# A change to a kernel

A Trainium2 kernel in raw Bass. Each change is traced through the code before it is run; then its result is given, and at the end why.

## The inputs

From the reference program:

~~~python
D_MODEL = 2048
BATCH = 1
SEQ = 256
DEPTH = 2
HEAD_DIM = 128
D_MIX = D_MODEL
N_HEADS_A = 10
N_HEADS_B = 6
N_HEADS_C = 8
N_HEADS_D = 8
IDX_HEADS = 16
IDX_DIM = 64
TOPK_MAX = 256
DILATED = ((128, 1), (512, 4), (2048, 16))
BLOCK = 128
ROPE_THETA = 10000.0
EPS = 1e-6
A_Q = N_HEADS_A * HEAD_DIM
IDX_Q = IDX_HEADS * IDX_DIM
B_W = N_HEADS_B * HEAD_DIM
C_W = N_HEADS_C * HEAD_DIM
D_W = N_HEADS_D * HEAD_DIM
SPLIT0 = (A_Q, HEAD_DIM, HEAD_DIM, IDX_Q, IDX_DIM, IDX_HEADS, B_W, B_W, B_W, D_MIX)
SPLIT1 = (C_W, C_W, C_W, D_W, D_W, D_W, N_HEADS_D, D_MIX)
IN0 = sum(SPLIT0)
IN1 = sum(SPLIT1)
F32 = jnp.float32
DEPTH_2 = 1
MIX_WIDTH = D_MODEL
NSA_HEADS = 8
NSA_KV_HEADS = 2
HEAD_DIM_2 = MIX_WIDTH // 2 // NSA_HEADS
NSA_WIDTH = NSA_HEADS * HEAD_DIM_2
GQA_GROUP = NSA_HEADS // NSA_KV_HEADS
KV_WIDTH = NSA_KV_HEADS * HEAD_DIM_2
ROPE_DIM = HEAD_DIM_2 // 4
ROPE_THETA_2 = 500000.0
CMP_LEN = 32
CMP_STRIDE = 16
CMP_HIDDEN = 2 * HEAD_DIM_2
SEL_LEN = 64
N_GATES = 3
def setup_inputs(seed=0):
    out = dict(first_inputs(seed))
    for name, value in second_inputs(seed + 1).items():
        if name != "x":
            out[name + "_2"] = value
    return out
def setup_inputs(seed=0):
    import zlib
    import numpy as np
    out = dict(_drawn_inputs(seed))
    spreads = {}
    factors = {'norm0': 3.512,
     'norm1': 4.839,
     'ff1_pre_g_2': 4.094,
     'ff1_post_g_2': 5.879,
     'mix_pre_g_2': 3.349,
     'mix_post_g_2': 13.265,
     'cmp_pos_k_2': 6.599,
     'nsa_gate_b_2': 46.309,
     'rg_b_a_2': 54.633,
     'rg_b_i_2': 40.988,
     'attn_out_g_2': 26.37,
     'rec_out_g_2': 26.669,
     'ff2_pre_g_2': 22.841,
     'ff2_post_g_2': 36.728,
     'ple_pre_g_2': 34.367,
     'ple_post_g_2': 25.248,
     'cmp_pos_v_2': 5.906,
     'conv_b_2': 4.946}
    for name, (base, spread) in spreads.items():
        noise = np.random.default_rng([zlib.crc32(name.encode()), seed]).standard_normal(out[name].shape)
        drawn = base * np.exp(spread * noise) if base else spread * noise
        out[name] = __import__('jax').numpy.asarray(drawn.astype(out[name].dtype))
    for name, factor in factors.items():
        out[name] = (out[name] * factor).astype(out[name].dtype)
    return out
~~~

## The kernel

This version passes the check below. Parts that the changes do not touch are left out, as marked.

~~~python
from contextlib import ExitStack
import numpy as np
import concourse.bass as bass
from concourse import mybir
F32 = mybir.dt.float32
F32R = mybir.dt.float32r
I32 = mybir.dt.int32
ACT = mybir.ActivationFunctionType
ALU = mybir.AluOpType
AX_X = mybir.AxisListType.X
P = 128
SEQ = 256
# ... lines 13 to 17 left out
UNIT = UC * BW
RAW = 4
# ... lines 20 to 65 left out
def build(nc, t):
    blocks, units_of, block_of = [], {}, {}
    def plan(w, c0, widths, chunks=KC):
        first = len(blocks)
        for width in widths:
# ... lines 71 to 95 left out
    L1_QKV = plan(t["w_in1"], 0, [BW] * 6)
    L1_FORGET = plan(t["w_in1"], FL, [BW])
    L1_REST = plan(t["w_in1"], 6 * BW, [BW] * 6)
    L1_GATE = plan(t["w_in1"], FL + BW, [BW] * 2 + [260, 260])
# ... lines 100 to 105 left out
    MIX_TOGETHER = in_turn([(t["w_in_2"], ZG + 352, 348, quarter(range(0, KC, UC))), (None, 0, 0, [None] * 4),
# ... lines 107 to 109 left out
    CMP = (MIX_TOGETHER + 1, MIX_TOGETHER + 3)
# ... lines 111 to 129 left out
    pair_of, drains_before, drains = {}, {}, [0, 0]
    for b in range(len(blocks)):
        if b not in (FF1, FF2):
            pair_of[b] = sum(drains) % 2
            drains_before[b] = drains[pair_of[b]]
            drains[pair_of[b]] += 1
# ... lines 136 to 142 left out
    with ExitStack() as ctx:
        def sb(name, shape, dt=F32):
            return ctx.enter_context(nc.sbuf_tensor(name, shape, dt))
        def sem(name):
            return ctx.enter_context(nc.semaphore(name))
        res = sb("res", [P, NT, D])
        with nc.sbuf_tensor("w_lo", [P, RAW, UNIT], F32R) as w_lo:
            pass
# ... lines 151 to 154 left out
        ident = sb("ident", [P, P])
        ones = sb("ones", [P, P])
        causal = sb("causal", [P, 3 * P])
        other_mask = sb("other_mask", [P, 3 * P])
        upto = sb("upto", [P, NT, SEQ])
# ... lines 160 to 163 left out
        cmp_ok = sb("cmp_ok", [P, 8 * NT * NCMP])
        position = sb("position", [P, 16], I32)[:, 0:NT]
# ... lines 166 to 175 stand in the diff
            pass
        with ExitStack() as forget_space:
# ... lines 178 to 183 stand in the diff
        z0 = z[:, 0:2 * W0].rearrange("p (t n) -> p t n", t=NT)
        z1 = z[:, 0:2 * W1].rearrange("p (t n) -> p t n", t=NT)
# ... lines 186 to 230 left out
        out_gain = z[:, W2 + ZX:W2 + ZX + D]
        out_part = z[:, 9264:9264 + NT * BW].rearrange("p (t n) -> p t n", t=NT)
# ... lines 233 to 240 stand in the diff
        turn_a, turn_b = (forget_rest[:, m, :] for m in range(2))
        cmp_vs = r0[:, 1024:2048]
# ... lines 243 to 259 left out
        drained = [sem("even_drained"), sem("odd_drained")]
# ... lines 261 to 287 left out
        block = ctx.enter_context(nc.Block())
        made = {n: sem(n) for n in (
# ... lines 290 to 296 stand in the diff
            "part_kept", "part_added", "ple_gated", "last_gate_tile", "last_gate_tanh", "outputs_weighted", "const_made")}
        drain_kind = {}
        gate_no = {}
        for b in range(len(blocks)):
            if b < L0_GATE or (L1_QKV <= b < L1_GATE and b != L1_FORGET) or (MIX_COMPRESSED <= b < OUT_PART and b not in CMP):
                drain_kind[b] = "copy"
            elif b == OUT_PART:
                drain_kind[b] = "part"
            elif b in KEPT:
                drain_kind[b] = "kept"
            elif MIX_OUT <= b < PROJ_AT_MIX:
                drain_kind[b] = "output"
            elif b < L0_OUT or b == L1_FORGET or L1_GATE <= b < L1_OUT:
                gate_no[b] = len(gate_no) + 1
                drain_kind[b] = "gate"
# ... lines 312 to 318 stand in the diff
            _, _, c0, width, _ = blocks[b]
            if b < L0_OUT:
                return z0[:, :, c0:c0 + width]
            if L1_QKV <= b < L1_OUT:
# ... lines 323 to 334 left out
        def summed(b):
            return ps[:, 2 * pair_of[b]:2 * pair_of[b] + 2, 0:blocks[b][3]]
# ... lines 337 to 345 left out
            for n in range(2 * pairs, count):
                body(n, n // 2, n % 2)
# ... lines 348 to 353 stand in the diff
            return (7, 4, 5, 6)[s]
        def landed_part(tile, u, j):
            b, place = block_of[u] if isinstance(u, int) else (FF1, 0)
            chunk = blocks[b][4][place]
# ... lines 358 to 364 left out
        def drained_before(b, pair):
            return sum(1 for x in pair_of if x < b and pair_of[x] == pair)
        def all_drained(eng, b):
            for pair in range(2):
                eng.wait_ge(drained[pair], drained_before(b, pair))
# ... lines 370 to 382 left out
        beside = [1, 0] * 8 + [3] + [4] * 3 + [3] * 3 + [4] + [2] * 6 + [3] + [1]
# ... lines 384 to 406 left out
        def _(sp):
# ... lines 408 to 431 left out
            def load_units(u0, u1):
                for u in range(u0, u1):
                    b, place = block_of[u]
# ... lines 435 to 477 left out
            sp.dma_start(other_mask[:], t["strict"]).then_inc(strict_landed, 16)
# ... lines 479 to 544 left out
        def _(pe):
            at = [0]
            def unit(u, j, k0, n, width, bank, first, last, x=(x_hi, x_lo), half=None, low=None, mid=None):
                hi = w_hi[:, j, :].rearrange("p (k n) -> p k n", k=UC)
                lo = w_lo[:, j, :].rearrange("p (k n) -> p k n", k=UC)
# ... lines 550 to 573 left out
            def unit_by_tile(u, j, k0, n, width, bank, first, last, x=(x_hi, x_lo), before=None, mid=None, low=None,
                             signal=False):
                pe.wait_ge(parts_ready, u + 1)
                hi = w_hi[:, j, :].rearrange("p (k n) -> p k n", k=UC)
                lo = w_lo[:, j, :].rearrange("p (k n) -> p k n", k=UC)
# ... lines 579 to 596 left out
            def advance(n, x=(x_hi, x_lo), low=None, mid=None):
                for _ in range(n):
                    u = at[0]
                    b, place = block_of[u]
                    _, _, _, width, units = blocks[b]
                    if place == 0 and drains_before[b]:
                        pe.wait_ge(drained[pair_of[b]], drains_before[b])
                    unit(u, u % RAW, *units[place], width, 2 * pair_of[b], place == 0, place == len(units) - 1, x,
                         low=low, mid=mid)
                    at[0] += 1
            def advance_half(half):
                u = at[0]
                b, place = block_of[u]
                _, _, _, width, units = blocks[b]
                if half == 0 and place == 0 and drains_before[b]:
                    pe.wait_ge(drained[pair_of[b]], drains_before[b])
                unit(u, u % RAW, *units[place], width, 2 * pair_of[b], place == 0, place == len(units) - 1, half=half)
                at[0] += half
            def advance_by_tile(x=(x_hi, x_lo), before=None, mid=None, low=None, signal=False):
                u = at[0]
                b, place = block_of[u]
                _, _, _, width, units = blocks[b]
                if place == 0 and drains_before[b]:
                    pe.wait_ge(drained[pair_of[b]], drains_before[b])
# ... lines 621 to 623 left out
            def run(b, count):
                u, _, _, width, units = blocks[b]
                def body(n, i, r):
                    pair = pair_of[b + r]
                    pe.wait_ge(drained[pair], i + drains_before[b + r])
# ... lines 629 to 700 left out
            def turn_qk(n):
# ... lines 702 to 704 left out
                for m, c0 in enumerate((q,) if keys_kept(n) else (q, k)):
                    for tt in range(NT):
                        i = nc.tensor.transpose(ps[:, 7, (2 * m + tt) * P:(2 * m + tt + 1) * P],
                                                zz[:, tt, c0:c0 + HD], ident[:])
                i.then_inc(qk_turned, 1)
            def logits(n):
                kind = jobs[n][4]
# ... lines 712 to 715 left out
                forget = kind == "forget"
# ... lines 717 to 719 left out
                if forget:
                    if n == 24:
                        pe.wait_ge(made["forget_ready"], 1)
                    i = nc.tensor.matmul(ps[:, 4, 0:3 * P], forget_pick[:, n - 24:n - 23].to_broadcast([P, P]),
                                         forget_parts[:], start=False, stop=True, skip_group_check=True)
                if kind == "window":
                    g = mixer_head(n) // 4
                    for tt in range(NT):
                        i = nc.tensor.matmul(ps[:, 4, 384 + 16 * tt:384 + 16 * tt + NCMP], qT[:, tt * P:(tt + 1) * P],
# ... lines 729 to 737 stand in the diff
                if n:
                    pe.wait_ge(probs_copied, n)
                for c in range(3):
                    i = nc.tensor.transpose(ps[:, 5, c * P:(c + 1) * P], prob[:, n % 2, c * P:(c + 1) * P], ident[:])
                i.then_inc(probs_turned, 1)
            def mix(n):
                zz, _, _, vv, _ = jobs[n]
                if n == 24:
                    all_drained(pe, L1_GATE)
# ... lines 747 to 753 left out
            def turn_y(layer, g):
# ... lines 755 to 757 left out
                if g == 0:
                    b = OUT_OF[layer]
                    pe.wait_ge(drained[pair_of[b]], drains_before[b])
# ... lines 761 to 774 left out
            def next_y(layer):
                place = block_of[at[0]][1]
                s = turned_before[f"y{layer}"] + 2 * (place + 1)
                pe.wait_ge(st_hi if place else st_done, s)
# ... lines 779 to 786 left out
            def turn_compressed():
                pe.wait_ge(drained[pair_of[OUT_PART]], drains_before[OUT_PART] + 1)
# ... lines 789 to 826 left out
            def heads(n0, n1):
                for n in range(n0, n1):
                    if n + 1 < n1:
                        if n + 1 == 24:
                            all_drained(pe, L1_REST + 4)
                        turn_qk(n + 1)
                    if n == 11:
# ... lines 834 to 839 stand in the diff
                        advance(1)
                    else:
# ... lines 842 to 848 stand in the diff
                        advance(2)
                    elif 24 <= n < 31:
                        advance(beside[n] - 1)
# ... lines 852 to 911 left out
            def residual_ready(s):
                b = L0_OUT + s // 2
                pe.wait_ge(drained[pair_of[b]], drains_before[b] + 1)
# ... lines 915 to 917 left out
            all_drained(pe, L1_FORGET - 1)
            turn_qk(16)
            advance(1)
            all_drained(pe, L1_FORGET)
# ... lines 922 to 926 left out
            def first_gate_unit(b):
                def unit_of(g, low, before=None, mid=None):
                    if g == 0 and not before:
                        pe.wait_ge(drained[1], drained_before(b, 1))
                    u = first_unit[b] + g
                    if before:
                        if g == 0:
                            staged_tile = before
                            def before(tt):
                                if tt == 0:
                                    pe.wait_ge(made["outputs_weighted"], 1)
                                else:
                                    pe.wait_ge(drained[1], drained_before(b, 1))
# ... lines 940 to 998 left out
            def until(u):
                while at[0] < u:
                    b, place = block_of[at[0]]
                    if b not in CMP:
                        advance(1)
                        continue
                    m = CMP.index(b)
                    j = at[0] % RAW
                    if place == 0:
                        pe.wait_ge(made["cmp_lo"], m + 1)
# ... lines 1009 to 1022 stand in the diff
                for b in range(LB):
                    for tt in range(NT):
                        i = nc.tensor.transpose(ps[:, 4 + b // 2, (b % 2) * SEQ + tt * P:(b % 2) * SEQ + (tt + 1) * P],
                                                z2[:, tt, c0 + b * P:c0 + (b + 1) * P], ident[:])
# ... lines 1027 to 1035 left out
            for m, c0 in enumerate((ZKC, ZVC)):
                for g in range(2):
                    for tt in range(NT):
                        i = nc.tensor.transpose(ps[:, 4 + m, g * SEQ + tt * P:g * SEQ + (tt + 1) * P],
                                                z2[:, tt, c0 + g * HD:c0 + (g + 1) * HD], ident[:])
                i.then_inc(made["cmp_turned"], 1)
            until(end_unit[MIX_TOGETHER + 2] + 1)
            all_drained(pe, CMP[1])
            pe.wait_ge(made["cmp_summed"], 2)
# ... lines 1045 to 1054 left out
            until(first_unit[MIX_Q] + 2)
            pe.wait_ge(made["rec_y_gelu"], 1)
            recurrent_gate(1, "rec_i_product")
# ... lines 1058 to 1067 stand in the diff
            pe.wait_ge(cmp_landed, 32)
            for k in range(2):
                nc.tensor.matmul(ps[:, 7, 0:32], cmp_w2[:, 0, k, :], cmp_hidT[:, 32 * k:32 * k + 32],
# ... lines 1071 to 1074 left out
            i.then_inc(made["cmp_kv_made"], 1)
# ... lines 1076 to 1110 left out
            def product_of_tile(u, x, tt):
                b, place = block_of[u]
# ... lines 1113 to 1117 left out
                hi, lo = (w[:, j, :].rearrange("p (k n) -> p k n", k=UC) for w in (w_hi, w_lo))
# ... lines 1119 to 1128 left out
            pe.wait_ge(drained[pair_of[PROJ_LAST]], drains_before[PROJ_LAST])
# ... lines 1130 to 1133 left out
        def _(act):
            act.dma_start(ident[:], t["ident"]).then_inc(ident_landed, 16)
# ... lines 1136 to 1139 left out
            tails, sums = [0], [0]
# ... lines 1141 to 1145 left out
            def split_hi(u, j):
                act.wait_ge(raw_landed[j], u * 4 + (16 - 4 * j))
                nc.scalar.activation(landed_part(w_hi, u, j), landed_part(raw, u, j), ACT.Copy).then_inc(hi_ready, 1)
            def first_hi(k0, k1, u=0):
                for k in range(k0, k1):
# ... lines 1151 to 1154 left out
                    nc.scalar.activation(first_part(w_hi, k, u), first_part(raw, k, u), ACT.Copy).then_inc(
# ... lines 1156 to 1162 left out
            def drain(b):
                kind = drain_kind[b]
                if kind == "residual":
                    act.wait_ge(drained[pair_of[b]], drains_before[b] + 1)
# ... lines 1167 to 1172 left out
                if kind == "copy":
# ... lines 1174 to 1176 left out
                    i.then_inc(drained[pair_of[b]], 1)
                elif kind == "part":
                    for tt in range(NT):
                        i = nc.scalar.activation(out_part[:, tt], summed(b)[:, tt], ACT.Copy)
                    i.then_inc(drained[pair_of[b]], 1)
# ... lines 1182 to 1184 left out
                elif kind == "output":
                    tail_sums([summed(b)[:, tt] for tt in range(NT)], b - MIX_OUT)
                elif kind == "gate":
                    both_loaded[0] = False
                    skip = 8 if b == L1_FORGET else 0
                    for tt in range(NT):
                        if skip:
                            nc.scalar.activation(place_of(b)[:, tt, 0:skip], summed(b)[:, tt, 0:skip], ACT.Copy,
# ... lines 1193 to 1196 left out
                elif kind == "tanh":
# ... lines 1198 to 1200 left out
                    i.then_inc(drained[pair_of[b]], 1)
# ... lines 1202 to 1204 left out
                        tail_sums([out2[:, tt, (j - 1) * BW:j * BW] for tt in range(NT)], j - 1)
                elif kind == "kept":
# ... lines 1207 to 1215 stand in the diff
                                             accum_out=sums[:, tt, j:j + 1])
                if done is None:
# ... lines 1218 to 1221 left out
            def mean_of(sums, scale, bias, dst):
                for tt in range(NT):
                    link(nc.scalar.activation(small[:, tt, :], sums[:, tt, :], ACT.Copy, scale=scale, bias=bias / 4,
                                              accum_out=dst[:, tt:tt + 1]))
            def tail_sums(rows, j, factor=1.0):
# ... lines 1227 to 1230 left out
                sums[0] += 1
                act.wait_ge(tail_squared, sums[0])
# ... lines 1233 to 1242 left out
            def advance(n, held=False):
                for _ in range(n):
                    u = at[0]
                    if not held:
                        split_next(u + PARTS)
                    b, place = block_of[u]
                    if place == len(blocks[b][4]) - 1:
                        drain(b)
                    at[0] += 1
            def until(u):
                advance(u - at[0])
            def run(b, count, zz, c0):
                u = first_unit[b]
                def body(n, i, r):
                    splits(n * 4 + (u + 2), 2, 4)
                    pair = pair_of[b + r]
# ... lines 1259 to 1262 left out
                    k.then_inc(drained[pair], 1)
# ... lines 1264 to 1282 left out
            def hi_tile(name, s):
                act.wait_ge(st_gained, gained_before[name] + s + 1)
                nc.scalar.activation(x_hi[:, 0:UC, s * P:(s + 1) * P], gained[:, s], ACT.Copy).then_inc(st_hi, 1)
            def next_hi(name, s):
                act.wait_ge(st_gained, gained_before[name] + s + 1)
                nc.scalar.activation(x_hi[:, s // 2 * UC:(s // 2 + 1) * UC, (s % 2) * P:(s % 2 + 1) * P],
                                     gained[:, s % 2], ACT.Copy).then_inc(st_hi, 1)
            def hi_group(name, g, gain=True):
                for s in (2 * g, 2 * g + 1):
                    dst = x_hi[:, g * UC:(g + 1) * UC, (s % 2) * P:(s % 2 + 1) * P]
                    if gain:
                        act.wait_ge(st_gained, gained_before[name] + s + 1)
                        nc.scalar.activation(dst, gained[:, s % 2], ACT.Copy).then_inc(st_hi, 1)
                    else:
                        act.wait_ge(st_turned, turned_before[name] + s + 1)
                        nc.scalar.activation(dst, ps[:, 6 + s % 2, :].rearrange("p (k n) -> p k n", k=UC),
                                             ACT.Copy).then_inc(st_hi, 1)
# ... lines 1300 to 1336 left out
            def last_and_first_block(name, norm, between=None):
# ... lines 1338 to 1343 left out
                for g in range(4):
# ... lines 1345 to 1348 left out
                        between(3)
                    if g == 1:
# ... lines 1351 to 1359 stand in the diff
                    act.wait_ge(logits_ready, n - 1)
                turned = slice(0, SEQ if keys_kept(n) else 2 * SEQ)
                nc.scalar.activation(qkT[:, n % 2, turned], ps[:, 7, turned], ACT.Copy).then_inc(qk_copied, 1)
# ... lines 1363 to 1392 left out
            def heads(n0, n1):
                held, rest, flush = lagging(advance)
                for n in range(n0, n1):
                    forget = jobs[n][4] == "forget"
                    if forget and beside[n] >= 2:
# ... lines 1398 to 1403 stand in the diff
                        held(n, True)
                    elif beside[n] >= 2 and not forget:
                        held(n)
                    if jobs[n][4] == "stick":
# ... lines 1408 to 1410 left out
                        if n != 17:
                            split_next(at[0] + PARTS)
# ... lines 1413 to 1420 stand in the diff
                    if n in (11, 30):
                        y_hi(n // 16, 0)
# ... lines 1423 to 1429 left out
            def mixer_heads():
# ... lines 1431 to 1433 left out
                for n in range(32, 48):
# ... lines 1435 to 1437 left out
                    if n == 36:
                        act.wait_ge(made["rec_ready"], 1)
                        act.wait_ge(parts_used, first_unit[MIX_Q2] + 2)
                        nc.scalar.activation(x_hi[:, LB:2 * LB, :], by_block(r1), ACT.Copy).then_inc(made["rec_hi"], 1)
# ... lines 1442 to 1446 left out
                    elif n == 44:
                        act.wait_ge(made["cmp_p_turned"], 1)
                        nc.scalar.activation(cmp_pT, ps[:, 2 * pair_of[OUT_PART], 0:SEQ], ACT.Copy).then_inc(
# ... lines 1450 to 1456 left out
            def y_hi(layer, g):
                for tt in range(NT):
                    s = 2 * g + tt
                    act.wait_ge(st_turned, turned_before[f"y{layer}"] + s + 1)
                    nc.scalar.activation(x_hi[:, g * UC:(g + 1) * UC, tt * P:(tt + 1) * P],
                                         ps[:, y_bank(layer, s), :].rearrange("p (k n) -> p k n", k=UC),
                                         ACT.Copy).then_inc(st_hi, 1)
# ... lines 1464 to 1470 left out
            def copy_idx(p):
# ... lines 1472 to 1476 left out
                nc.scalar.activation(qkT[:, p % 2, 0:SEQ], ps[:, 7, 0:SEQ], ACT.Copy).then_inc(idx_copied, 1)
# ... lines 1478 to 1524 left out
            def feed_forward(b, no, hname):
                u0 = first_unit[b]
                h0 = no * FB
                def hidden_hi(i, dst=h_hi, bank=6):
                    for s in range(2):
                        act.wait_ge(st_turned, i * 2 + (turned_before[hname] + s + 1))
                        nc.scalar.activation(dst[:, 0:UC, s * P:(s + 1) * P],
                                             ps[:, bank + s, :].rearrange("p (k n) -> p k n", k=UC),
                                             ACT.Copy).then_inc(st_hi, 1)
# ... lines 1534 to 1573 left out
            feed_forward(FF1, 0, "h1")
            tiled_first_block("mix", updated_norm(0))
# ... lines 1576 to 1582 stand in the diff
            nc.scalar.activation(r_pad[:, :, 3:3 + SEQ], four(), ACT.Copy).then_inc(made["rec_padded"], 1)
            until(first_unit[MIX_Y] + 1)
            act.wait_ge(made["rec_r_product"], 1)
# ... lines 1586 to 1593 left out
            nc.scalar.activation(work[:, 0:2048].rearrange("p (b n) -> p b n", b=LB), four(),
                                 ACT.Gelu_apprx_tanh).then_inc(made["rec_y_gelu"], 1)
# ... lines 1596 to 1603 left out
            i.then_inc(made["rec_i_tanh"], 1)
            until(first_unit[MIX_WINDOW])
            act.wait_ge(made["rec_square"], 1)
# ... lines 1607 to 1618 stand in the diff
            nc.scalar.activation(cmp_kT, ps[:, 7, 0:32], ACT.Copy).then_inc(made["cmp_kv_ready"], 1)
            until(first_unit[MIX_SELECTED] + 2)
            act.wait_ge(made["rec_summed"], 1)
            link(nc.scalar.activation(r0[:, 0:SEQ], ps[:, 4, 0:SEQ], ACT.Copy, scale=1.0 / LRU, bias=EPS))
# ... lines 1623 to 1628 left out
            def scale_attention(s):
                tt, g = s % 2, s // 2
                act.wait_ge(made["attn_scaled"], tt + 1)
                nc.scalar.activation(attn_rows[s], o_attn[:, tt, g * BW:(g + 1) * BW], ACT.Copy,
                                     scale=attn_rstd[:, tt:tt + 1]).then_inc(st_scaled, 1)
            def attention_hi(s):
                tt, g = s % 2, s // 2
                act.wait_ge(st_gained, gained_before["attn"] + s + 1)
                nc.scalar.activation(x_hi[:, g * UC:(g + 1) * UC, tt * P:(tt + 1) * P], gained[:, tt],
                                     ACT.Copy).then_inc(st_hi, 1)
# ... lines 1639 to 1659 left out
            for s in range(2):
                act.wait_ge(st_turned, turned_before["p"] + s + 1)
                nc.scalar.activation(p_hi[:, :, s * P:(s + 1) * P],
                                     ps[:, 6 + s, 0:2 * P].rearrange("p (k n) -> p k n", k=2),
                                     ACT.Copy).then_inc(st_hi, 1)
# ... lines 1665 to 1690 left out
        def _(dve):
# ... lines 1692 to 1700 left out
            def split_lo(u, j):
                dve.wait_ge(hi_ready, u + 1)
                V.tensor_tensor(landed_part(w_lo, u, j), landed_part(raw, u, j), landed_part(w_hi, u, j).bitcast(F32),
                                ALU.subtract).then_inc(parts_ready, 1)
            def first_lo(k0, k1, u=0):
                for k in range(k0, k1):
# ... lines 1707 to 1710 left out
                    V.tensor_tensor(first_part(w_lo, k, u), first_part(raw, k, u), first_part(w_hi, k, u).bitcast(F32),
                                    ALU.subtract).then_inc(first_lo_ready if k < UC - 1 else parts_ready, 1)
# ... lines 1713 to 1715 left out
            def drain(b):
                kind = drain_kind[b]
                done = lambda: dve.wait_ge(parts_used, end_unit[b])
                if kind == "residual":
                    done()
                    V.scalar_tensor_tensor(place_of(b), summed(b), 0.5, place_of(b), ALU.mult,
                                           ALU.add).then_inc(drained[pair_of[b]], 1)
                elif kind == "output":
# ... lines 1724 to 1729 left out
                    V.tensor_tensor(place_of(b), out_part if j == 2 else summed(b), gain_row(j, out_gain),
                                    ALU.mult).then_inc(drained[pair_of[b]], 1)
                elif kind == "gate":
                    skip = 8 if b == L1_FORGET else 0
                    dve.wait_ge(gate_tanh, gate_no[b])
                    V.scalar_tensor_tensor(place_of(b)[:, :, skip:], place_of(b)[:, :, skip:], 1.0,
                                           summed(b)[:, :, skip:], ALU.add, ALU.mult).then_inc(drained[pair_of[b]], 1)
                elif kind == "tanh" and b < PLE_GATE + 3:
                    dve.wait_ge(drained[pair_of[b]], drains_before[b] + 1)
# ... lines 1739 to 1751 left out
            def advance(n, held=False):
                for _ in range(n):
                    u = at[0]
                    if not held:
                        split_next(u + PARTS)
                    b, place = block_of[u]
                    if place == len(blocks[b][4]) - 1:
                        drain(b)
                    at[0] += 1
# ... lines 1761 to 1899 left out
            def negate(n):
                kind = jobs[n][4]
# ... lines 1902 to 1913 left out
            def stick_logits(n):
# ... lines 1915 to 1917 left out
                V.scalar_tensor_tensor(neg[:, n % 2, :], ps[:, 4, 0:384], SCALE, other_mask[:], ALU.mult,
                                       ALU.subtract).then_inc(negated, 1)
            def stick_sums(n):
# ... lines 1921 to 1928 left out
                V.tensor_tensor(neg[:, n % 2, :], neg[:, n % 2, :], rest_b, ALU.subtract).then_inc(arg_ready, 1)
            def ones_row(n):
                return ones[:, 0:1].to_broadcast([P, n])
            def write_out(n):
                zz, q, _, _, kind = jobs[n]
# ... lines 1934 to 1943 left out
                for tt in range(NT):
                    if kind in ("selected", "window"):
                        dst = o_attn[:, tt, h * HD:(h + 1) * HD]
                        if kind == "window":
# ... lines 1948 to 1955 left out
            def forget_sums():
                dve.wait_ge(gate_tanh, gate_no[L1_FORGET])
                b = forget_b.unsqueeze(1).to_broadcast([P, NT, 8])
                V.tensor_tensor(forget_x, z1[:, :, FL:FL + 8], b, ALU.add).then_inc(made["forget_sum"], 1)
            def forget_logs():
# ... lines 1961 to 1964 left out
                for c in (0, 32):
                    i = V.tensor_scalar(forget_wide[:, :, c:c + 8], forget_x, 1.0 / SCALE, None, ALU.mult)
                i.then_inc(made["forget_ln"], 1)
            def forget_lo():
# ... lines 1969 to 1975 stand in the diff
                V.tensor_tensor(forget_pick[:], ident[:, 0:8], ident[:, 32:40],
                                ALU.add).then_inc(made["forget_cleared"], 1)
# ... lines 1978 to 2044 left out
            def finish_unit():
                b, place = block_of[at[0]]
# ... lines 2047 to 2049 left out
            def mixer_heads():
                split_at = (33, 35, 36, 39, 40, 42, 46)
                u = first_unit[MIX_Q2] + PARTS
                for n in range(32, 48):
# ... lines 2054 to 2063 left out
                    elif n == 37:
                        dve.wait_ge(made["rec_hi"], 1)
                        V.tensor_tensor(x_lo[:, LB:2 * LB, :], by_block(r1), x_hi[:, LB:2 * LB, :].bitcast(F32),
                                        ALU.subtract).then_inc(made["rec_lo"], 1)
# ... lines 2068 to 2263 left out
            def feed_forward(b, no, hname):
                u0 = first_unit[b]
                h0 = no * FB
                def hidden_lo(i, hi=h_hi, lo=h_lo, bank=6):
                    for s in range(2):
                        dve.wait_ge(st_hi, i * 2 + (turned_before[hname] + s + 1))
                        V.tensor_tensor(lo[:, 0:UC, s * P:(s + 1) * P],
                                        ps[:, bank + s, :].rearrange("p (k n) -> p k n", k=UC),
                                        hi[:, 0:UC, s * P:(s + 1) * P].bitcast(F32), ALU.subtract).then_inc(st_done, 1)
# ... lines 2273 to 2353 left out
            for m in range(2):
                V.memset(cmp_x[m].rearrange("p (l g c) -> p l g c", l=32, g=2)[:, :, :, NCMP:16], 0.0)
# ... lines 2356 to 2360 left out
            for m, pos in enumerate((POSK, POSV)):
                dve.wait_ge(made["cmp_turned"], m + 1)
                x = cmp_x[m].rearrange("p (l g c) -> p l g c", l=32, g=2)
# ... lines 2364 to 2369 left out
                            ALU.add)
                i.then_inc(made["cmp_summed"], 1)
# ... lines 2372 to 2379 stand in the diff
            V.tensor_tensor(nsa_gates, z2[:, :, ZG:ZG + 24], bias, ALU.add).then_inc(made["nsa_gate_sum"], 1)
            until(end_unit[MIX_TOGETHER + 2] + 2)
# ... lines 2382 to 2423 left out
            dve.wait_ge(made["cmp_kv_made"], 1)
# ... lines 2425 to 2457 left out
            for s in range(2):
                dve.wait_ge(st_hi, turned_before["p"] + s + 1)
                V.tensor_tensor(p_lo[:, :, s * P:(s + 1) * P],
                                ps[:, 6 + s, 0:2 * P].rearrange("p (k n) -> p k n", k=2),
                                p_hi[:, :, s * P:(s + 1) * P].bitcast(F32), ALU.subtract).then_inc(st_done, 1)
# ... lines 2463 to 2465 left out
            def last_outputs(tt):
# ... lines 2467 to 2471 left out
                else:
                    i.then_inc(drained[pair_of[b]], 1)
                    dve.wait_ge(drained[pair_of[b]], drains_before[b] + 1)
# ... lines 2475 to 2556 left out
~~~

## The check

Each version is built for the chip and then run in the instruction-level simulator with its race detector on. The run must end, and the outputs must be finite and agree with the reference within bounds. A version can fail by a data race, a semaphore race, a deadlock, NaN or inf, wrong values, a read of memory that it has not written, or a refusal by the build. The simulator fills memory that was never written with NaN and refuses most reads of bytes that still belong to an earlier tile. The race detector takes semaphore waits and drains, with what follows from them, as order. Queue order serves between TensorE's matmuls and transposes, except in the row-tile case below; on another engine it does not order a compute instruction's write after an earlier compute instruction's read, whatever the distance. It also counts as data races, when nothing orders them, two engines on one PSUM bank and 32-partition quadrant, reads included; two matmuls from different row tiles of one tiling mode into one bank and quadrant; and two Pool instructions in which different Q7 cores both read or both write the same 16 partitions, the cores being counted from each operand's start partition. A wait on an engine's compute instruction covers its earlier compute instructions. Most reads of SBUF or PSUM bytes last written under another tensor's name are refused, padding included.

## Change 1, to the kernel above

~~~diff
--- before.py
+++ after.py
@@ -166,10 +166,12 @@
         z = sb("z", [P, 2 * W1 + 48])
         with nc.sbuf_tensor("work", [P, 4096], F32) as work:
             pass
-        with nc.sbuf_tensor("value_parts", [P, 2, 1024], F32R) as value_parts:
+        with nc.sbuf_tensor("value_parts", [P, 32, 2, 32], F32R) as value_parts:
             pass
         scaled = sb("scaled", [P, 2, BW])
         gained = sb("gained", [P, 2, UC, P])
+        with nc.sbuf_tensor("key_parts", [P, 32, 2, 32], F32R) as key_parts:
+            pass
         h_hi = sb("h_hi", [P, UC, SEQ], F32R)
         h_lo = sb("h_lo", [P, UC, SEQ], F32R)
         with nc.sbuf_tensor("forget_rest", [P, NT, SEQ], F32) as forget_rest:
@@ -178,6 +180,7 @@
             forget_parts = forget_space.enter_context(nc.sbuf_tensor("forget_parts", [P, 3 * P], F32R))
             forget_pick = forget_space.enter_context(nc.sbuf_tensor("forget_pick", [P, 8], F32R))
             forget_wide = forget_space.enter_context(nc.sbuf_tensor("forget_wide", [P, NT, P], F32))
+            forget_raw = forget_space.enter_context(nc.sbuf_tensor("forget_raw", [P, SEQ], F32))
         p_hi = sb("p_hi", [P, 2, SEQ], F32R)
         p_lo = sb("p_lo", [P, 2, SEQ], F32R)
         ps = ctx.enter_context(nc.psum_tensor("ps", [P, 8, BW], F32))
@@ -233,8 +236,10 @@
         cmp_w2 = z[:, 15432:15944].rearrange("p (m k n) -> p m k n", m=2, k=2)
         cmp_kT = z[:, 15944:15976]
         cmp_x = [r2[:, 1024 * m:1024 * m + 1024] for m in range(2)]
-        cmp_parts = [[h[:].rearrange("p k s -> p (k s)") for h in (h_hi, h_lo)], [value_parts[:, m] for m in range(2)]]
-        cmp_hid = [upto[0:32, m, :] for m in range(2)]
+        cmp_x_rows = [x.rearrange("p (l n) -> p l n", l=32) for x in cmp_x]
+        cmp_parts = [key_parts, value_parts]
+        cmp_hid = [upto[0:64, m, :] for m in range(2)]
+        cmp_fold = other_mask[0:64, 64:96]
         cmp_hidT = other_mask[:, 0:64]
         cmp_hidT_heads = rope128[:].rearrange("p c t n -> p (c t n)").rearrange("p (k m) -> p k m", k=2)
         cmp_pT = other_mask[:, 128:384]
@@ -290,7 +295,7 @@
             "rec_x_turned", "rec_y_turned", "rec_padded", "rec_y_gelu", "rec_conv", "rec_r_product", "rec_r_tanh",
             "rec_log_a", "rec_a", "rec_i_product", "rec_i_tanh", "rec_square", "rec_root", "rec_out_squared",
             "rec_summed", "rec_norm_root", "rec_ready", "rec_hi", "rec_lo", "lam_exp",
-            "cmp_turned", "cmp_summed", "cmp_hi", "cmp_lo", "cmp_hid_turned", "cmp_hidT_ready", "cmp_kv_made",
+            "cmp_turned", "cmp_fold_made", "cmp_summed", "cmp_hi", "cmp_lo", "cmp_hid_turned", "cmp_hidT_ready", "cmp_kv_made",
             "cmp_kv_ready", "cmp_negated", "cmp_probs", "cmp_weighted", "cmp_p_turned", "cmp_p_copied", "cmp_mixed",
             "cmp_added", "attn_squared", "attn_based", "attn_rooted", "attn_left", "attn_scaled", "angle_ready", "angle_sin", "nsa_gate_sum", "nsa_gate_tanh", "forget_sum", "forget_ln",
             "forget_cleared", "forget_biased", "forget_hi", "forget_ready",
@@ -312,7 +317,7 @@
             elif b < L1_QKV or L1_OUT <= b < FF1:
                 drain_kind[b] = "residual"
             elif b in CMP:
-                drain_kind[b] = "gelu"
+                drain_kind[b] = "compressed"
             elif PLE_GATE <= b < PROJ_LAST:
                 drain_kind[b] = "tanh"
         def place_of(b):
@@ -348,6 +353,7 @@
         def turn_bank(s):
             return 4 + (s + 2) % 4
         OUT_OF = (L0_OUT, L1_OUT)
+        FORGET_PAIR = 1 - pair_of[L1_REST + 4]
         def y_bank(layer, s):
             return 2 * pair_of[OUT_OF[layer]] + s if s < 2 else (7, 4, 5, 6, 7, 4)[s - 2]
         def attn_bank(s):
@@ -729,9 +735,11 @@
                                              cmp_kT[:, 16 * g:16 * g + NCMP], start=True, stop=True)
                 i.then_inc(logits_ready, 1)
             def forget_bias():
+                b, pair = L1_REST + 4, FORGET_PAIR
                 pe.wait_ge(made["forget_ln"], 2)
-                nc.tensor.matmul(ps[:, 6, SEQ:2 * SEQ], forget_wide[:, 0], upto[:, 0, :], start=True, stop=False)
-                nc.tensor.matmul(ps[:, 6, SEQ + P:2 * SEQ], forget_wide[:, 1], upto[:, 1, P:SEQ], start=False,
+                pe.wait_ge(drained[pair], drained_before(b, pair))
+                nc.tensor.matmul(ps[:, 2 * pair, 0:SEQ], forget_wide[:, 0], upto[:, 0, :], start=True, stop=False)
+                nc.tensor.matmul(ps[:, 2 * pair, P:SEQ], forget_wide[:, 1], upto[:, 1, P:SEQ], start=False,
                                  stop=True).then_inc(made["forget_biased"], 1)
             def turn_probs(n):
                 pe.wait_ge(probs_ready, n + 1)
@@ -834,6 +842,10 @@
                         turn_y(0, 0)
                     if n < 16:
                         advance_half(n % 2)
+                    elif n == 22:
+                        advance(2)
+                        pe.wait_ge(made["forget_hi"], 1)
+                        advance(beside[n] - 2)
                     elif jobs[n][4] == "stick":
                         advance(beside[n])
                     elif n < 31:
@@ -842,7 +854,7 @@
                         next_y(1)
                     if n > n0:
                         mix(n - 1)
-                    if n == 22:
+                    if n == 21:
                         forget_bias()
                     if n == 30:
                         turn_y(1, 0)
@@ -1009,14 +1021,11 @@
                         pe.wait_ge(drained[pair_of[b]], drains_before[b])
                     pe.wait_ge(parts_ready, at[0] + 1)
                     hi, lo = (w[:, j, :].rearrange("p (l n) -> p l n", l=8) for w in (w_hi, w_lo))
-                    x = cmp_parts[m]
                     for l in range(8):
-                        c = (8 * place + l) * 32
-                        o = ps[0:32, 2 * pair_of[b], 0:256]
-                        nc.tensor.matmul(o, x[0][:, c:c + 32], hi[:, l, :], start=place + l == 0, stop=False)
-                        nc.tensor.matmul(o, x[0][:, c:c + 32], lo[:, l, :], start=False, stop=False)
-                        i = nc.tensor.matmul(o, x[1][:, c:c + 32], hi[:, l, :], start=False,
-                                             stop=place == 3 and l == 7)
+                        x = cmp_parts[m][:, 8 * place + l].rearrange("p m n -> p (m n)")
+                        o = ps[0:64, 2 * pair_of[b], 0:256]
+                        nc.tensor.matmul(o, x, hi[:, l, :], start=place + l == 0, stop=False)
+                        i = nc.tensor.matmul(o, x, lo[:, l, :], start=False, stop=place == 3 and l == 7)
                     i.then_inc(parts_used, 1)
                     at[0] += 1
             def turn_channels(c0):
@@ -1058,10 +1067,11 @@
             until(first_unit[MIX_WINDOW])
             pe.wait_ge(made["rec_i_tanh"], 1)
             all_drained(pe, CMP[1] + 1)
+            pe.wait_ge(made["cmp_fold_made"], 1)
             for m in range(2):
                 for k in range(2):
-                    i = nc.tensor.transpose(ps[:, 6, 64 * m + 32 * k:64 * m + 32 * k + 32],
-                                            cmp_hid[m][:, k * P:(k + 1) * P], ident[0:32, 0:32])
+                    i = nc.tensor.matmul(ps[:, 6, 64 * m + 32 * k:64 * m + 32 * k + 32],
+                                         cmp_hid[m][:, k * P:(k + 1) * P], cmp_fold, start=True, stop=True)
             i.then_inc(made["cmp_hid_turned"], 1)
             until(first_unit[MIX_WINDOW] + 2)
             pe.wait_ge(made["cmp_hidT_ready"], 1)
@@ -1207,9 +1217,9 @@
                     for tt in range(NT):
                         i = nc.scalar.activation(place_of(b)[:, tt], summed(b)[:, tt], ACT.Copy)
                     i.then_inc(drained[pair_of[b]], 1)
-                elif kind == "gelu":
-                    nc.scalar.activation(cmp_hid[CMP.index(b)], ps[0:32, 2 * pair_of[b], 0:256],
-                                         ACT.Gelu_apprx_tanh).then_inc(drained[pair_of[b]], 1)
+                elif kind == "compressed":
+                    nc.scalar.activation(cmp_hid[CMP.index(b)], ps[0:64, 2 * pair_of[b], 0:256],
+                                         ACT.Copy).then_inc(drained[pair_of[b]], 1)
             def squares(rows, sums, j, done=None):
                 for tt in range(NT):
                     i = nc.scalar.activation(scaled[:, tt, 0:BW], rows[tt], ACT.Square,
@@ -1351,9 +1361,10 @@
                         hi_group(name, 3)
             def forget_hi():
                 act.wait_ge(made["forget_biased"], 1)
-                nc.scalar.activation(forget_parts[:, P:3 * P], ps[:, 6, SEQ:2 * SEQ], ACT.Copy)
-                nc.scalar.activation(forget_parts[:, 0:P], ps[:, 6, SEQ:SEQ + P],
-                                     ACT.Copy).then_inc(made["forget_hi"], 1)
+                sums = ps[:, 2 * FORGET_PAIR, 0:SEQ]
+                nc.scalar.activation(forget_raw[32:64], sums[32:64], ACT.Copy)
+                nc.scalar.activation(forget_parts[:, P:3 * P], sums, ACT.Copy)
+                nc.scalar.activation(forget_parts[:, 0:P], sums[:, 0:P], ACT.Copy).then_inc(made["forget_hi"], 1)
             def copy_qk(n):
                 act.wait_ge(qk_turned, n + 1)
                 if n >= 2:
@@ -1398,6 +1409,8 @@
                         held(n)
                     if n + 1 < n1:
                         copy_qk(n + 1)
+                    if n == 22:
+                        forget_hi()
                     if n == 17:
                         split_next(at[0] + PARTS)
                         split_next(at[0] + PARTS + 1)
@@ -1413,8 +1426,6 @@
                         stick_exponents(n)
                     else:
                         exponents(n)
-                    if n == 22:
-                        forget_hi()
                     if beside[n] < 2:
                         held(n)
                     rest(n, jobs[n][4] == "stick")
@@ -1576,7 +1587,7 @@
             until(first_unit[MIX_REC] + 3)
             for m in range(2):
                 act.wait_ge(made["cmp_summed"], m + 1)
-                nc.scalar.activation(cmp_parts[m][0], cmp_x[m], ACT.Copy).then_inc(made["cmp_hi"], 1)
+                nc.scalar.activation(cmp_parts[m][:, :, 0], cmp_x_rows[m], ACT.Copy).then_inc(made["cmp_hi"], 1)
             until(end_unit[MIX_TOGETHER + 2] + 2)
             four = lambda: ps[:, 4:8, :].rearrange("p k (b n) -> p (k b) n", b=2)
             act.wait_ge(made["rec_x_turned"], 1)
@@ -1607,12 +1618,12 @@
             nc.scalar.activation(r2, r2, ACT.Sqrt, scale=-1.0).then_inc(made["rec_root"], 1)
             until(first_unit[MIX_WINDOW] + 1)
             act.wait_ge(made["cmp_hid_turned"], 1)
-            nc.scalar.activation(cmp_hidT, ps[:, 6, 0:64], ACT.Copy)
+            nc.scalar.activation(cmp_hidT, ps[:, 6, 0:64], ACT.Gelu_apprx_tanh)
             for k in range(2):
                 i = nc.scalar.activation(
                     cmp_hidT_heads[:, k, :].rearrange("p (g h c) -> p g h c", g=2, h=4),
                     ps[:, 6, 64 + 32 * k:96 + 32 * k].rearrange("p (g c) -> p g c", g=2).unsqueeze(2).to_broadcast(
-                        [P, 2, 4, 16]), ACT.Copy)
+                        [P, 2, 4, 16]), ACT.Gelu_apprx_tanh)
             i.then_inc(made["cmp_hidT_ready"], 1)
             until(first_unit[MIX_WINDOW] + 3)
             act.wait_ge(made["cmp_kv_made"], 1)
@@ -1969,7 +1980,7 @@
                 dve.wait_ge(made["forget_hi"], 1)
                 for c, width in ((P, 2 * P), (0, P)):
                     lows = forget_parts[32:64, c:c + width]
-                    i = V.tensor_tensor(lows, ps[32:64, 6, SEQ:SEQ + width], lows.bitcast(F32), ALU.subtract)
+                    i = V.tensor_tensor(lows, forget_raw[32:64, 0:width], lows.bitcast(F32), ALU.subtract)
                 i.then_inc(made["forget_ready"], 1)
             def forget_picks():
                 V.memset(forget_wide[:], 0.0)
@@ -2372,8 +2383,9 @@
             advance(1)
             for m in range(2):
                 dve.wait_ge(made["cmp_hi"], m + 1)
-                V.tensor_tensor(cmp_parts[m][1], cmp_x[m], cmp_parts[m][0].bitcast(F32),
+                V.tensor_tensor(cmp_parts[m][:, :, 1], cmp_x_rows[m], cmp_parts[m][:, :, 0].bitcast(F32),
                                 ALU.subtract).then_inc(made["cmp_lo"], 1)
+            V.tensor_tensor(cmp_fold, ident[0:64, 0:32], ident[0:64, 32:64], ALU.add).then_inc(made["cmp_fold_made"], 1)
             until(first_unit[MIX_TOGETHER] + 4)
             bias = gate_bias.unsqueeze(1).to_broadcast([P, NT, 24])
             all_drained(dve, MIX_TOGETHER)
~~~

### Trace

1. The hunks in order.
- `value_parts` becomes [P,32,2,32]; `key_parts` of the same shape is laid over the `h_hi`/`h_lo` space.
- `forget_raw` [P,256] F32 joins `forget_space`, under `p_hi`/`p_lo`.
- `cmp_x_rows`, `cmp_parts`, `cmp_hid` (64 rows of `upto`) and `cmp_fold` (`other_mask[0:64, 64:96]`) are set.
- Semaphore `cmp_fold_made` is new; kind "gelu" becomes "compressed"; `FORGET_PAIR` is new.
- `forget_bias` moves from bank 6 to bank `2*FORGET_PAIR`, and from head 22 to head 21; head 22 on PE splits its advance around a `forget_hi` wait.
- CMP products go from three matmuls of 32 rows to two of 64.
- The hidden-row transposes become matmuls with the fold; the CMP drain becomes a Copy.
- ACT `forget_hi` writes `forget_raw` too, and moves ahead of `stick_exponents(22)`.
- The hi and lo parts are interleaved; Gelu moves after the fold; `forget_lo` reads `forget_raw`; DVE makes the fold.

2. Space. `key_parts` takes 32·2·32·4 = 8192 bytes. `h_hi` and `h_lo` are each UC·256·4; with UC = 4 (a 512-column bank viewed as `k=UC` of 128) that is 4096 each, so 8192 together. `value_parts` stays 8192 bytes over `scaled` and `gained`, 4096 each. The forget space is 1536 + 32 + 1024 + 1024 = 3616 bytes, below the 4096 of `p_hi` plus `p_lo`. Nothing grows.

3. Does the new interleaving let ACT overwrite live bytes? ACT now writes hi parts into the `gained` half and the `h_lo` half, which previously received lo parts from DVE. Readers of `gained` are ACT's and DVE's splits. ACT first does `act.wait_ge(made["cmp_summed"], m + 1)`, a DVE increment following `dve.wait_ge(made["cmp_turned"], m + 1)`. The check lets a wait cover the engine's earlier instructions, so earlier DVE reads and PE reads of FF1's `h_lo` are ordered. DVE's lo writes follow `dve.wait_ge(made["cmp_hi"], m + 1)`, which covers ACT's uses of `scaled`. That wait closes the overlap.

4. Are all 64 stationary columns written under the new names? ACT fills `[:, :, 0]` and DVE fills `[:, :, 1]`, each for 32 by 32 elements. PE waits `made["cmp_lo"], m + 1` at place 0 of each CMP block. For place 0, l 0 the index is 0; for place 1, l 3 it is 11; for place 3, l 7 it is 31. Everything read is written, and both tensors remain F32R.

5. Arithmetic of CMP. Rows 0:32 hold x_hi·(w_hi+w_lo) and rows 32:64 hold x_lo·(w_hi+w_lo). The first matmul has `start=place + l == 0`; the final one stops at place 3, l 7. Output is 64 partitions by 256 columns in one bank. The drain reads `ps[0:64, ...]` into `upto[0:64, m, :]`, 256 columns. Shapes agree, and a product lo·lo is merely added.

6. The fold. `ident[0:64, 0:32]` plus `ident[0:64, 32:64]` has a one at row p, column c when p = c or p = c + 32. The matmul takes lhsT [64,128] and rhs [64,32], giving [128,32] = (hi row + lo row) transposed. Gelu is applied after the sum, as a nonlinear function requires; four closed groups use disjoint columns of bank 6. The Trainium skill's PSUM page says that `first_mm` clears bits and not data, so an earlier group's finished values stay. K = 64 starts at partition 0 for all four, so there is one row tile.

7. Could the fold write race? It lands at columns 64:96, between `cmp_hidT` (0:64) and `cmp_pT` (128:384). The printed earlier readers are DVE's `stick_logits`; `negated` from them feeds later work that returns to DVE through many waits before the mixer's projections. PE reads after `pe.wait_ge(made["cmp_fold_made"], 1)`, and the one increment matches. DVE inputs both start at partition 0. Whether a left-out line also places something at 64:96, or in `upto` rows 32:64, is not visible.

8. Kind "compressed": the printed tests need only `drain_kind` and the ACT branch to match, and both are renamed. The common preamble of ACT's `drain` is left out; a test on "gelu" there cannot be excluded. `drained[pair_of[b]]` still gets one increment.

9. Where does PE stand at head 21? With four units per block, L1_FORGET gets 1 unit before the loop and 3 at head 16. Heads 17, 18, 19 run L1_REST+0, +1, +2. Head 20 runs three units of L1_REST+3; head 21 runs its last and two of L1_REST+4. So `forget_bias` runs halfway through L1_REST+4, and the opposite pair is that of L1_REST+3 and +5.

10. Is that bank free? `pe.wait_ge(drained[pair], drained_before(b, pair))` counts blocks before L1_REST+4 in that pair, so L1_REST+3 is drained. At head 22 `advance(2)` finishes L1_REST+4; then `made["forget_hi"]` is awaited and `advance(1)` opens L1_REST+5 in the pair. ACT is the bank's only other reader, since DVE now uses `forget_raw`. So no PSUM conflict or overwritten sum remains here.

11. Can that wait cycle? ACT at head 22 does `copy_qk(23)`, then `forget_hi()`, then `held(22)`. `copy_qk(23)` needs `turn_qk(23)`, issued before PE's advance, and `logits_ready` at 22, meaning head 21's logits. If `held(22)` drains L1_REST+4, PE has already finished it in `advance(2)`. ACT's splits two or three units ahead overwrite slots of units PE has used; `PARTS` itself is left out. `forget_biased` comes from PE head 21. No cycle shows.

12. Can `forget_bias` at head 21 cycle? It needs `forget_ln` at 2, from forget gate work that L1_FORGET makes available after head 16, and the drain of L1_REST+3, whose last unit PE issues at the start of head 21. ACT calls `held(21)` after `copy_qk(22)` and before `stick_exponents(21)`. The bodies of `lagging` and DVE's `heads`, which place `forget_logs`, are left out; if either defers past work PE issues after `forget_bias`, it would hang. The printed lines do not show such a deferral.

13. `forget_hi` and `forget_lo`. ACT copies `sums[32:64]` to `forget_raw[32:64]`, then both hi ranges; the increment is on the last, and a wait on it covers the earlier ones. DVE reads `forget_raw[32:64, 0:width]` for widths 256 and 128, all written. Both inputs and the output start at partition 32, so quadrants match. `p_lo` is rewritten only later, by DVE itself after ACT's `st_hi`. The values equal the former PSUM operand.

14. Weighing. No certain fault appears. The riskiest new access is the forget sum placed in a projection bank, closed before by the `drained[pair]` wait and after by `pe.wait_ge(made["forget_hi"], 1)`. The residue is a deadlock through the left-out schedules of step 12, then a hidden overlay from step 7. The forecast is a pass.

Verdict before the run: it passes the check (chance of passing: 77 in 100).

### Result

The version passed the check. It also gave the right result on a Trainium2 chip.

## Why change 1 passed

A near version deadlocked:

~~~text
DeadlockException: Deadlock detected!
simulate(): machine quiescent with 57 timeline(s) still parked — deadlock:
  core 0 I-11181: parked on SemWait { wait: SyncWait { sync_type: semaphore, id: 219, ant_name: Some("forget_biased"), wait_mode: sem_ge_imm, wait_value: Some(1), wait_reg: None }, receive_overhead_ns: 8 }
  core 0 I-13403: parked on SemWait { wait: SyncWait { sync_type: semaphore, id: 110, ant_name: Some("hi_ready"), wait_mode: sem_ge_imm, wait_value: Some(120), wait_reg: None }, receive_overhead_ns: 7 }
[cut]
~~~

From that version to this one (the hunks that bear on the fault; 3 others are left out):

~~~diff
--- before.py
+++ after.py
@@ -734,7 +736,9 @@
                 i.then_inc(logits_ready, 1)
             def forget_bias():
+                b, pair = L1_REST + 4, FORGET_PAIR
                 pe.wait_ge(made["forget_ln"], 2)
-                nc.tensor.matmul(ps[:, 6, SEQ:2 * SEQ], forget_wide[:, 0], upto[:, 0, :], start=True, stop=False)
-                nc.tensor.matmul(ps[:, 6, SEQ + P:2 * SEQ], forget_wide[:, 1], upto[:, 1, P:SEQ], start=False,
+                pe.wait_ge(drained[pair], drained_before(b, pair))
+                nc.tensor.matmul(ps[:, 2 * pair, 0:SEQ], forget_wide[:, 0], upto[:, 0, :], start=True, stop=False)
+                nc.tensor.matmul(ps[:, 2 * pair, P:SEQ], forget_wide[:, 1], upto[:, 1, P:SEQ], start=False,
                                  stop=True).then_inc(made["forget_biased"], 1)
             def turn_probs(n):
@@ -839,4 +843,8 @@
                     if n < 16:
                         advance_half(n % 2)
+                    elif n == 22:
+                        advance(2)
+                        pe.wait_ge(made["forget_hi"], 1)
+                        advance(beside[n] - 2)
                     elif jobs[n][4] == "stick":
                         advance(beside[n])
@@ -847,6 +855,6 @@
                     if n > n0:
                         mix(n - 1)
-                    if 16 <= n < 26:
-                        print('PE', n, block_of[at[0]], at[0], 'L1', L1_QKV, L1_FORGET, L1_REST, L1_GATE)
+                    if n == 21:
+                        forget_bias()
                     if n == 30:
                         turn_y(1, 0)
@@ -1354,7 +1362,8 @@
             def forget_hi():
                 act.wait_ge(made["forget_biased"], 1)
-                nc.scalar.activation(forget_parts[:, P:3 * P], ps[:, 6, SEQ:2 * SEQ], ACT.Copy)
-                nc.scalar.activation(forget_parts[:, 0:P], ps[:, 6, SEQ:SEQ + P],
-                                     ACT.Copy).then_inc(made["forget_hi"], 1)
+                sums = ps[:, 2 * FORGET_PAIR, 0:SEQ]
+                nc.scalar.activation(forget_raw[32:64], sums[32:64], ACT.Copy)
+                nc.scalar.activation(forget_parts[:, P:3 * P], sums, ACT.Copy)
+                nc.scalar.activation(forget_parts[:, 0:P], sums[:, 0:P], ACT.Copy).then_inc(made["forget_hi"], 1)
             def copy_qk(n):
                 act.wait_ge(qk_turned, n + 1)
~~~

The place most easily broken is the forget sum's hand-over from PE to ACT. `forget_hi` waits with `act.wait_ge(made["forget_biased"], 1)`, and the only printed increment is `stop=True).then_inc(made["forget_biased"], 1)` inside `forget_bias`. The line that keeps it right is `if n == 21:` with `forget_bias()`.

In the near version a `print` stood in that place, so no printed line called `forget_bias`. Its message parks I-11181 on `forget_biased` at 1, likely ACT in `forget_hi`. The wait on `hi_ready` at 120 is likely DVE's `split_lo` behind the stopped ACT splits. The rule comes from the code: a wait needs an issued increment.

In the passing version the call precedes PE's head 22 wait on `forget_hi`. The sum sits in `ps[:, 2 * pair, ...]` between L1_REST+3, drained through `drained[pair]`, and L1_REST+5, held back by `pe.wait_ge(made["forget_hi"], 1)`. Dropping either of those waits was not run. DVE reads `forget_raw`, so ACT's copies are the bank's last reads before reuse.

The result reports a correct run on a Trainium2 chip as well, separately from the simulator.

The trace in hindsight. Steps 9 to 12 decided it. The unit count recounts: one unit before the loop plus `beside` 3, 4, 4, 4, 3 puts head 21 on the last unit of L1_REST+3 and two of L1_REST+4, assuming four units per block, a size not printed. Step 12 rested on the left-out `lagging` and DVE `heads`, step 8 on the left-out `drain` preamble, and step 7 on unseen overlays; the pass settles these for this version. Step 12 named a hang around `forget_bias` as the main doubt. The near run hung there because the call was absent, not because of deferred work. The passing version has the call.

To carry over. When a helper that raises a semaphore is moved to another loop trip, check that its call remains and does not stand behind a wait that needs its increment, and that its borrowed PSUM bank is drained before and read out before reuse.
